# A change to a kernel

A Trainium2 kernel in raw Bass. Each change is traced through the code before it is run; then its result is given, and at the end why.

## The inputs

From the reference program:

~~~python
D_MODEL = 1024
BATCH = 1
SEQ = 512
DEPTH = 2
DEC_BATCH = 8
DEC_SEQ = 4
PAST_LEN = 2048
PAGE_SIZE = 128
N_HEADS = 8
N_KV_HEADS = 2
HEAD_DIM = D_MODEL // N_HEADS
KV_GROUP = N_HEADS // N_KV_HEADS
ROT_DIM = HEAD_DIM // 4
IDX_HEADS = 8
IDX_DIM = 64
IDX_ROT = IDX_DIM // 4
TOPK_MAX = 256
CONV_CH = D_MODEL
CONV_W = 3
D_FF = 4 * D_MODEL
N_META = 16
ROPE_THETA = 500000.0
QBLK = 128
LN_EPS = 1e-5
ALPHA = (2 * DEPTH) ** 0.25
BETA = (8 * DEPTH) ** -0.25
Q_W = N_HEADS * HEAD_DIM
KV_W = N_KV_HEADS * HEAD_DIM
IQ_W = IDX_HEADS * IDX_DIM
SPLITS = (Q_W, KV_W, KV_W, IQ_W, IDX_DIM, IDX_HEADS, CONV_CH, CONV_CH, CONV_CH, D_MODEL, D_MODEL)
P_TOTAL = Q_W + 2 * KV_W + IQ_W + IDX_DIM + IDX_HEADS + 3 * CONV_CH + 2 * D_MODEL
kernel_name = 'dsa_shortconv_gated_hybrid_step'
_drawn_inputs = setup_inputs
def setup_inputs(seed: int = 0) -> dict:
    key = jax.random.key(seed)
    ks = jax.random.split(key, 24)
    n_pages = PAST_LEN // PAGE_SIZE
    n_pool = (DEC_BATCH * n_pages * 5) // 4
    f32 = jnp.float32
    nrm = lambda k, s: jax.random.normal(k, s, f32)
    perm = jax.random.permutation(ks[0], n_pool)[:DEC_BATCH * n_pages]
    return {
        'x_prompt': nrm(ks[1], (BATCH, SEQ, D_MODEL)),
        'x_sample': nrm(ks[2], (DEC_BATCH, DEC_SEQ, D_MODEL)),
        'cache_k': nrm(ks[3], (DEPTH, n_pool, PAGE_SIZE, N_KV_HEADS, HEAD_DIM)),
        'cache_v': nrm(ks[4], (DEPTH, n_pool, PAGE_SIZE, N_KV_HEADS, HEAD_DIM)),
        'cache_idx_k': nrm(ks[5], (DEPTH, n_pool, PAGE_SIZE, IDX_DIM)),
        'state_conv': nrm(ks[6], (DEPTH, DEC_BATCH, CONV_W - 1, CONV_CH)),
        'page_table': perm.reshape(DEC_BATCH, n_pages).astype(jnp.int32),
        'meta_tokens': nrm(ks[7], (N_META, D_MODEL)),
        'w_in': nrm(ks[8], (DEPTH, D_MODEL, P_TOTAL)) * D_MODEL ** -0.5,
        'conv_w': nrm(ks[9], (DEPTH, CONV_W, CONV_CH)) * CONV_W ** -0.5,
        'w_attn_out': nrm(ks[10], (DEPTH, Q_W, D_MODEL)) * Q_W ** -0.5,
        'w_conv_out': nrm(ks[11], (DEPTH, CONV_CH, D_MODEL)) * CONV_CH ** -0.5,
        'w_o': nrm(ks[12], (DEPTH, D_MODEL, D_MODEL)) * (D_MODEL ** -0.5 * BETA),
        'ln1_g': 1.0 + 0.02 * nrm(ks[13], (DEPTH, D_MODEL)),
        'ln1_b': 0.02 * nrm(ks[14], (DEPTH, D_MODEL)),
        'w_up': nrm(ks[15], (DEPTH, D_MODEL, D_FF)) * D_MODEL ** -0.5,
        'w_down': nrm(ks[16], (DEPTH, D_FF, D_MODEL)) * (D_FF ** -0.5 * BETA),
        'ln2_g': 1.0 + 0.02 * nrm(ks[17], (DEPTH, D_MODEL)),
        'ln2_b': 0.02 * nrm(ks[18], (DEPTH, D_MODEL)),
    }
def setup_inputs(seed=0):
    import zlib
    import numpy as np
    out = dict(_drawn_inputs(seed))
    spreads = {}
    factors = {}
    for name, (base, spread) in spreads.items():
        noise = np.random.default_rng([zlib.crc32(name.encode()), seed]).standard_normal(out[name].shape)
        drawn = base * np.exp(spread * noise) if base else spread * noise
        out[name] = __import__('jax').numpy.asarray(drawn.astype(out[name].dtype))
    for name, factor in factors.items():
        out[name] = (out[name] * factor).astype(out[name].dtype)
    return out
~~~

## The kernel

This version passes the check below. Parts that the changes do not touch are left out, as marked.

~~~python
from contextlib import ExitStack, contextmanager
import concourse.bass as bass
from concourse import mybir
F32 = mybir.dt.float32
F32R = mybir.dt.float32r
BF16 = mybir.dt.bfloat16
I32 = mybir.dt.int32
U32 = mybir.dt.uint32
ACT = mybir.ActivationFunctionType
ALU = mybir.AluOpType
AX_X = mybir.AxisListType.X
P = 128
DM = 1024
KC = DM // P
DEPTH = 2
SEQ, N_META = 512, 16
RP = SEQ + N_META
NB, NS = 8, 4
RS = NB * NS
R = RP + RS
RH = R // 2
HEADS, KVH, HD = 8, 2, 128
GRP = HEADS // KVH
IH, ID = 8, 64
ROT, IDX_ROT = HD // 4, ID // 4
HEAD_LINKS = 16
KV_W = KVH * HD
PAST, PAGE = 2048, 128
NPG = PAST // PAGE
TPP = PAST // P
KEYS_S = PAST + RS
# ... lines 32 to 47 left out
TILES = [(0, 128), (128, 128), (256, 128), (384, 128), (512, 16), (528, 32)]
PTILES = TILES[:5]
KW = [min(c + 128, RP) for c, _ in PTILES]
USES = (73, 72)
SLOT_USES = (62, 62, 6, 5, 5, 5)
PAIR_USES = 60
READY, HIDDEN = 56, 38
QH, GA, GATES, CONV, GB, AO, WO, MLP = -1, 0, 1, 4, 5, 6, 7, 8
P1_SLOT, P1_SLOT_USE = (2, 3, 4, 5, 0, 1, 2, 4, 5), (0, 0, 0, 0, 0, 0, 1, 1, 1)
ORDER = (4, 0, 1, 2, 3)
def phase_use(s, ph):
    return (9, 8)[s] + 4 * ph
def slot_use(ph):
    return 5 + 4 * ph
def gate_use(k, hh, i):
    n = 3 * hh + k
    return n % 2, i * 3 + (phase_use(n % 2, GATES) + n // 2)
def gate_slot_use(k, hh, i):
    return i * 3 + (slot_use(GATES) + (3 * hh + k) // 2)
JOBS = ([(0, 0), (0, 1), (0, 4), (0, 2), (0, 3)] + [(c, r) for c in (1, 2, 3) for r in range(4)]
# ... lines 68 to 73 stand in the diff
    return 512 * (j % 2)
# ... lines 75 to 80 stand in the diff
    eng.sem_inc(started, 1)
class Chain:
    def __init__(self, eng, sem, started):
        self.eng, self.sem, self.started, self.base, self.k = eng, sem, started, 0, 0
    def link(self, ins, alone=False):
        ins.then_inc(self.sem, 1)
        self.k += 1
        self.eng.wait_ge(self.sem, self.base + self.k)
        if alone:
            apart(self.eng, self.started)
    def wait(self, behind=0):
# ... lines 92 to 105 left out
def trunk_program(nc, a):
    with ExitStack() as ctx:
        def sb(name, shape, dt):
            return ctx.enter_context(nc.sbuf_tensor(name, shape, dt))
# ... lines 110 to 113 left out
        def at(name, shape, dt, off):
            return nc.alloc_sbuf_tensor_at(name, shape, dt, offset=off)
        BIG = KC * R * 4
        X = sb("X", [P, KC, R], F32)
        off_axh, off_axl, off_ahh, off_ahl = (arena(n, BIG) for n in ("r_axh", "r_axl", "r_ahh", "r_ahl"))
        AXh, AXl = at("AXh", [P, KC, R], F32R, off_axh), at("AXl", [P, KC, R], F32R, off_axl)
        AHh, AHl = at("AHh", [P, KC, R], F32R, off_ahh), at("AHl", [P, KC, R], F32R, off_ahl)
        KVB = [[at(f"KVB{s}{b4}", [P, 4, KV_W], F32, o + 4096 * b4) for b4 in range(4)]
               for s, o in enumerate((off_ahh, off_ahl + 1536))]
        assert off_ahl == off_ahh + BIG
# ... lines 124 to 130 stand in the diff
        RSTD = at("RSTD", [P, R], F32, off_q + 4 * R)
        XS, SS = at("XS", [P, R], F32, off_q + 8 * R), at("SS", [P, R], F32, off_q + 12 * R)
        off_sg = arena("r_sg", BIG)
# ... lines 134 to 140 stand in the diff
        for r in range(1, 5):
            TK.append(at(f"TK{r}", [P, KW[r]], F32, o))
            o += 4 * KW[r]
# ... lines 144 to 152 stand in the diff
        QCOS, QSIN = at("QCOS", [32, R], F32, off_u + 4480), at("QSIN", [32, R], F32, off_u + 6720)
        KI, KD = at("KI", [P, R], F32, off_u + 8960), at("KD", [P, R], F32, off_u + 11200)
        KDl = at("KDl", [P, R], F32R, off_u + 11200)
        QS = at("QS", [P, NB, IH, NS], F32, off_u + 13440)
        PP = [at(f"PP{i}", [P, RP], F32, off_u + 4576 + 2112 * i) for i in range(2)]
        PPT = [at(f"PPT{i}", [P, 512], F32, off_u + 8800 + 2048 * i) for i in range(2)]
        QT = at("QT", [P, KVH, GRP * 16], F32, off_u + 12896)
        BLK = at("BLK", [P, P], F32, off_u + 13408)
        bs = at("bs", [P, 16], F32, off_u + 13920)
        MS = at("MS", [RS, KEYS_S], BF16, off_u)
        QP = at("QP", [P, NB, KVH, HEADS, NS], F32, off_u + 4160)
        KTR = [at(f"KTR{i}", [P, 512], F32, off_u + 6208 + 2048 * i) for i in range(4)]
        MT = [at(f"MT{i}", [P, R], F32, off_u + 2240 * i) for i in range(4)]
        NAT = [at(f"NAT{i}", [P, DM], F32, off_u + 4096 * i) for i in range(2)]
        ST = [sb(f"ST{s}", [P, KC, P], F32) for s in range(2)]
        WH = [sb(f"WH{s}", [P, KC, P], F32R) for s in range(2)]
# ... lines 169 to 172 left out
        KT = sb("KT", [P, KVH, R], F32)
        VN = sb("VN", [P, 6, KV_W], F32)
        off_m = arena("r_m", 2 * sum(KW[1:]) + 4 * KEYS_S)
        MP, o = [None], off_m
        for r in range(1, 5):
            MP.append(at(f"MP{r}", [P, KW[r]], BF16, o))
            o += 2 * KW[r]
        TKX, ZK = at("TKX", [P, 544], F32, o), at("ZK", [P, 544], F32, o + 2176)
        JK = at("JK", [P, 544], BF16, o + 4352)
        PS_S = at("PS_S", [P, KEYS_S], F32, off_m)
        O_S = at("O_S", [P, KV_W], F32, off_m + 8320)
# ... lines 184 to 190 stand in the diff
        WKN = at("WKN", [P, 6, ID + IH], F32, off_w)
        CSN = at("CSN", [P, 2, P], F32, off_w)
        ident = sb("ident", [P, P], F32)
        identb = sb("identb", [P, P], BF16)
        repb = sb("repb", [16, GRP * 16], BF16)
# ... lines 196 to 214 left out
        eps, one = sb("eps", [P, 1], F32), sb("one", [P, 1], F32)
        PS = [ctx.enter_context(nc.psum_tensor(f"PS{s}", [P, 2, 512], F32)) for s in range(2)]
        PB = ctx.enter_context(nc.psum_tensor("PB", [P, 4, 512], F32))
        HALF = [PS[i // 2][:, i % 2, 0:RH] for i in range(4)]
        def k_bank(t):
# ... lines 220 to 225 stand in the diff
            return PS[t % 2] if t < 4 else PB[:, 2 * (t - 4):2 * (t - 4) + 2, :]
        def x_rows(t, hb):
            return x_banks(t)[:, hb, :].rearrange("p (c r) -> p c r", r=P)[:, :, 0:XT[t][1]]
        def sem(name):
            return ctx.enter_context(nc.semaphore(name))
        loaded = [sem(f"loaded{s}") for s in range(2)]
        hi_done = [sem(f"hi_done{s}") for s in range(2)]
        lo_done = [sem(f"lo_done{s}") for s in range(2)]
        mm_done = [sem(f"mm_done{s}") for s in range(6)]
        half_mm, half_ea, half_ed, v1_ev = sem("half_mm"), sem("half_ea"), sem("half_ed"), sem("v1_ev")
        hid_ready = sem("hid_ready")
        evac_done = [sem(f"evac_done{s}") for s in range(2)]
        started = sem("started")
        a_ready = sem("a_ready")
        dve_own = sem("dve_own")
# ... lines 241 to 244 left out
        ki_ready, kv_ready, q_ready = sem("ki_ready"), sem("kv_ready"), sem("q_ready")
        qi_split = sem("qi_split")
        ki_t, ki_e, wi_mm, wib_ready = sem("ki_t"), sem("ki_e"), sem("wi_mm"), sem("wib_ready")
        kv_t, kv_e = sem("kv_t"), sem("kv_e")
        out_small = sem("out_small")
        out_k, out_v = [sem(f"out_k{i}") for i in range(2)], sem("out_v")
        sc_mm, sc_relu, sc_acc = sem("sc_mm"), sem("sc_relu"), sem("sc_acc")
        kit_t, kit_e, ss_step, ss_mm, ss_relu = (sem("kit_t"), sem("kit_e"), sem("ss_step"), sem("ss_mm"),
                                                 sem("ss_relu"))
# ... lines 254 to 256 left out
        inv_done = sem("inv_done")
# ... lines 258 to 284 left out
        def _(sp):
            def load(s, n, src):
                sp.wait_ge(lo_done[s], n + 1)
# ... lines 288 to 306 left out
            for l in range(DEPTH):
                def use(s, n):
                    return l * USES[s] + n
# ... lines 310 to 350 left out
        def _(pool):
# ... lines 352 to 452 left out
        def _(pe):
            for s in range(6):
                pe.sem_inc(mm_done[s], 1)
            def products(out, slot, hi, lo, k, r0, r1):
                for x, y in ((WH[slot], hi), (WL[slot], hi), (WH[slot], lo)):
                    mm = pe.matmul(out, x[:, k, :], y[:, k, r0:r1], start=(k == 0 and y is hi and x is WH[slot]),
                                   stop=(k == KC - 1 and y is lo))
                return mm
            def unit(s, u, e, hi, lo, ready=None, slot=None, out=None, after=a_ready):
                slot, out = s if slot is None else slot, PS[s] if out is None else out
                pe.wait_ge(lo_done[s], u + 2)
                if e is not None:
                    pe.wait_ge(evac_done[s], e + 1)
                for k in range(KC):
                    if ready is not None:
                        pe.wait_ge(after, ready + k)
                    mm = pair_products(out, slot, hi, lo, k)
                mm.then_inc(mm_done[slot], 1)
            def pair_products(out, slot, hi, lo, k):
                for x, y in ((WH[slot], hi), (WL[slot], hi), (WH[slot], lo)):
                    for h in range(2):
                        mm = pe.matmul(out[:, h, 0:RH], x[:, k, :], y[:, k, RH * h:RH * h + RH],
                                       start=(k == 0 and y is hi and x is WH[slot]), stop=(k == KC - 1 and y is lo))
                return mm
            def half_unit(i, s, u, slot, ev, hi, lo, ready=None):
                h = i // 6
                if h == 0:
                    pe.wait_ge(lo_done[s], u + 2)
                if ev is not None:
                    pe.wait_ge(*ev)
                for k in range(KC):
                    if ready is not None:
                        pe.wait_ge(a_ready, ready + k)
                    mm = products(HALF[i % 4], slot, hi, lo, k, RH * h, RH * h + RH)
                if h == 0:
                    mm.then_inc(half_mm, 1)
                else:
                    mm.then_inc(mm_done[slot], 1)
# ... lines 491 to 501 left out
            for t, (c0, n) in enumerate(XT):
# ... lines 503 to 505 left out
                for c in range(KC):
                    tr = pe.transpose(x_banks(t)[:, c // 4, P * (c % 4):P * (c % 4) + n],
                                      XIN[t][0:n, P * c:P * c + P], ident[0:n, 0:n])
                tr.then_inc(setup_t, 1)
            pe.wait_ge(setup_e, 4)
            apart(pe, started)
            for l in range(DEPTH):
                def use(s, n):
                    return l * USES[s] + n
# ... lines 515 to 529 left out
                    pe.transpose(PB[:, 0, 0:112], PALL[0:112, :], ident[0:112, 0:112]).then_inc(params_t, 1)
                for i in range(6, 12):
                    p1_half(i)
                pe.wait_ge(half_ea, l * 24 + 10)
                unit(0, use(0, 3), l * PAIR_USES, AXh, AXl, slot=2)
# ... lines 535 to 544 stand in the diff
                    tr = pe.transpose(PB[0:n, 0, 80 * t:80 * t + 72], KI[0:72, c0:c0 + n], ident[0:72, 0:72])
                tr.then_inc(ki_t, 1)
# ... lines 547 to 556 stand in the diff
                    for h in range(KVH):
                        pe.transpose(PB[0:n, 2 + t % 2, P * h:P * h + P], KT[:, h, c0:c0 + n], ident[:, :])
# ... lines 559 to 623 stand in the diff
                        pe.matmul(PB[32 * b:32 * b + 32, 0, :], WIB[:, g, :], RELU_S[g][:, 512 * b:512 * b + 512],
                                  start=(g == 0), stop=(g == 1))
                for g in range(2):
# ... lines 627 to 636 stand in the diff
                    for _ in range(n):
                        u, k = gate_k[0] // KC, gate_k[0] % KC
                        s = u % 2
                        if k == 0:
                            pe.wait_ge(lo_done[s], use(s, phase_use(s, GATES) + u // 2 + 2))
                            pe.wait_ge(evac_done[s], l * PAIR_USES + slot_use(GATES) + u // 2 + 1)
                        mm = pair_products(PS[s], s, AXh, AXl, k)
                        if k == KC - 1:
                            mm.then_inc(mm_done[s], 1)
                        gate_k[0] += 1
                def p_logits(j):
# ... lines 648 to 655 left out
                    for k0 in range(0, KW[r], 512):
                        k1 = min(k0 + 512, KW[r])
# ... lines 658 to 662 left out
                        mm = pe.matmul(bank, q, KT[:, n, k0:k1], start=False, stop=True)
                    mm.then_inc(lp_mm, 1)
                def p_transposes(j):
# ... lines 666 to 671 left out
                    for kt in range(keys(r)):
                        k1 = min(P, KW[r] - P * kt)
                        tr = pe.transpose(PB[0:k1, 2, m * kt:m * kt + m], PP[j % 2][0:m, P * kt:P * kt + k1],
                                          ident[0:m, 0:m])
                    tr.then_inc(pp_t, 1)
                def p_values(j):
# ... lines 678 to 685 left out
                    for kt in range(keys(r)):
                        k1 = min(P, KW[r] - P * kt)
                        mm = pe.matmul(PB[:, 3, 0:m], VN[0:k1, kt, HD * n:HD * n + HD],
                                       PPT[j % 2][0:k1, m * kt:m * kt + m], start=(kt == 0), stop=(kt == keys(r) - 1))
                    mm.then_inc(op_mm, 1)
# ... lines 691 to 701 left out
                pe.wait_ge(q_ready, l + 1)
# ... lines 703 to 727 left out
                def gb_products(n):
                    for _ in range(n):
                        u, k = gb_k[0] // KC, gb_k[0] % KC
                        s = u % 2
                        if k == 0:
                            pe.wait_ge(lo_done[s], l * USES[s] + phase_use(s, GB) + u // 2 + 2)
                            if u == 0:
                                pe.wait_ge(evac_done[0], l * PAIR_USES + slot_use(GB) + 1)
                            else:
                                pe.wait_ge(evac_done[1 - s], l * PAIR_USES + slot_use(GB) + (u - 1) // 2 + 2)
                        mm = pair_products(PS[0], s, AXh, AXl, k)
# ... lines 739 to 747 left out
                def o_transposes(g):
                    pe.wait_ge(os_e, l * 2 + g + 1)
                    for n in range(KVH):
                        tr = pe.transpose(PB[:, 3, KV_W + P * n:KV_W + P * n + P], O_S[:, HD * n:HD * n + HD], ident[:, :])
                    tr.then_inc(ot_t, 1)
                for g in range(2):
                    def k_transposes(t):
# ... lines 755 to 762 left out
                        for j in range(4):
                            tr = pe.transpose(bank[:, P * j:P * j + P], KVB[c % 2][b4][:, j, HD * n:HD * n + HD], ident[:, :])
# ... lines 765 to 768 left out
                    def logits(q):
# ... lines 770 to 774 left out
                        for b4 in range(4):
                            mm = pe.matmul(PB[32 * b4:32 * b4 + 32, c, :],
# ... lines 777 to 801 left out
                    def pt_transposes(c):
# ... lines 803 to 805 left out
                        for j in range(w):
                            tr = pe.transpose(bank[0:kn, P * j:P * j + P],
                                              PS_S[:, 512 * c + P * j:512 * c + P * j + kn], ident[:, :])
                        tr.then_inc(pt_t, 1)
                    def values(c):
# ... lines 811 to 815 left out
                        for j in range(w):
                            for b4 in range(4):
# ... lines 818 to 821 left out
                                mm = pe.matmul(out_s[32 * b4:32 * b4 + 32, :], pt, vv,
# ... lines 823 to 846 left out
                for h in range(2):
                    for k in range(KC):
# ... lines 849 to 852 left out
                        mm = products(PS[0][:, h, 0:RH], 0, AXh, AXl, k, RH * h, RH * h + RH)
# ... lines 854 to 914 left out
            for t, (c0, n) in enumerate([(16 + P * j, P) for j in range(4)] + [(RP, RS)]):
# ... lines 916 to 922 left out
                for c in range(KC):
                    tr = pe.transpose(PS[t % 2][0:n, c // 4, P * (c % 4):P * (c % 4) + P], X[:, c, c0:c0 + n], ident[:, :])
                tr.then_inc(y_t, 1)
        @block.scalar
        def _(act):
            def high(s, u, slot, w):
                act.wait_ge(loaded[s], u * 16 + 16)
                act.wait_ge(mm_done[slot], w + 1)
                act.copy(WH[slot][:, :, :], ST[s][:, :, :]).then_inc(hi_done[s], 1)
            def halves(dst):
                return dst.rearrange("p (h r) -> p h r", h=2)
            def evac(s, u, w, fn):
                high(s, u + 1, s, w + 1)
                act.wait_ge(mm_done[s], w + 2)
                apart(act, started)
                fn().then_inc(evac_done[s], 1)
# ... lines 939 to 941 left out
            def half_done(l, group, i, slot, w):
                if i < 6:
                    act.wait_ge(half_mm, l * 24 + 6 * group + i + 1)
                else:
                    act.wait_ge(mm_done[slot], l * SLOT_USES[slot] + w + 2)
# ... lines 947 to 952 left out
            def ln_root(q):
                h = q % 2
                act.wait_ge(ln_var, q + 1)
                act.activation(SD[:, RH * h:RH * h + RH], PB[:, 2 * h + 1, 0:RH], ACT.Sqrt, bias=eps[:, 0:1]).then_inc(ln_sd, 1)
            def ln_shift(q, c0, c1):
                h, j = q % 2, q // 2 % 2
                for c in range(c0, c1):
# ... lines 960 to 962 left out
                    act.activation(x, x, ACT.Identity, bias=b).then_inc(ln_aff, 1)
# ... lines 964 to 987 left out
            for l in range(DEPTH):
                def use(s, n):
                    return l * USES[s] + n
                dsts = (QI[:, 0, :], QI[:, 1, :], QI[:, 2, :], QI[:, 3, :], KI[:, :], KT[:, 0, :])
                def p1_half(i):
                    half_done(l, 0, i, P1_SLOT[i % 6], 0)
                    h = i // 6
                    act.copy(dsts[i % 6][:, RH * h:RH * h + RH], HALF[i % 4]).then_inc(half_ea, 1)
# ... lines 996 to 1018 left out
                for s in range(2):
                    if s == 1:
                        p1_half(11)
                    high(s, use(s, phase_use(s, QH)), s, l * SLOT_USES[s] + slot_use(QH))
                for s, slot, dst in ((0, 2, KT[:, 1, :]), (1, 4, VT[:, 0, :])):
                    act.wait_ge(mm_done[slot], l * SLOT_USES[slot] + 3)
# ... lines 1025 to 1036 stand in the diff
                act.copy(WKN[0:RS, 5, :], PB[0:RS, 0, 400:472]).then_inc(ki_e, 1)
                act.wait_ge(ki_e, l + 1)
                act.dma_start(a["o_ik"][l:l + 1, 0, 0:512, :].rearrange("o (t p) d -> (o p) t d", p=P),
                              WKN[:, 0:4, 0:ID]).then_inc(out_small, 16)
                act.dma_start(a["o_ik"][l:l + 1, 0, 512:RP, :].rearrange("o p d -> (o p) d"),
# ... lines 1042 to 1047 stand in the diff
                        act.wait_ge(out_k[t % 2], l * 48 + 16 * (t // 2))
                    act.copy(KNS[t % 2][0:n, :], PB[0:n, 2 + t % 2, 0:256])
                    act.copy(VN[0:n, t, :], PB[0:n, 2 + t % 2, 256:512]).then_inc(kv_e, 1)
                    act.wait_ge(kv_e, l * 6 + t + 1)
                    apart(act, started)
                    if t < 5:
                        kd = a["o_k"][l:l + 1, 0, c0:c0 + n].rearrange("o r h d -> (o r) (h d)")
                        vd = a["o_v"][l:l + 1, 0, c0:c0 + n].rearrange("o r h d -> (o r) (h d)")
                    else:
                        kd = a["o_ks"][l:l + 1].rearrange("o b s h d -> (o b s) (h d)")
# ... lines 1058 to 1110 stand in the diff
                act.wait_ge(mp_ready, l + 1)
                apart(act, started)
                for n in range(KVH):
                    e = act.copy(QT[:, n, :].rearrange("p (h s) -> p h s", h=GRP), Q[:, GRP * n:GRP * n + GRP, SEQ:RP])
                e.then_inc(qst_done, 1)
                jobs = l * len(JOBS)
# ... lines 1117 to 1126 left out
                def p_norm(j):
# ... lines 1128 to 1130 left out
                    act.mul(PP[j % 2][0:m, 0:KW[r]], PP[j % 2][0:m, 0:KW[r]], stp[0:m, j % 2, 3:4]).then_inc(pp_norm, 1)
                def p_out(j):
# ... lines 1133 to 1137 left out
                    else:
                        act.copy(Q[:, c, P * r:P * r + P], PB[:, 3, 0:P]).then_inc(op_e, 1)
# ... lines 1140 to 1142 left out
                def gate_h(u):
                    s = u % 2
                    act.wait_ge(mm_done[s], l * SLOT_USES[s] + slot_use(GATES) + u // 2 + 2)
# ... lines 1146 to 1150 left out
                    act.copy(UE[:, 2 + RP:UE_W].rearrange("p (b t) -> p b t", t=6)[:, :, 2:6],
                             PS[s][:, 1, RP - RH:RH].rearrange("p (b t) -> p b t", t=NS)).then_inc(evac_done[s], 1)
# ... lines 1153 to 1166 left out
                act.copy(CSN[0:16, 1, :], PB[0:16, 0, P:2 * P]).then_inc(cso_e, 1)
# ... lines 1168 to 1178 left out
                def gb(u):
                    s = u % 2
                    high(s, use(s, phase_use(s, GB) + u // 2 + 1), s, l * SLOT_USES[s] + slot_use(GB) + u // 2 + 1)
                    act.wait_ge(mm_done[s], l * SLOT_USES[s] + slot_use(GB) + u // 2 + 2)
# ... lines 1183 to 1185 left out
                    act.activation(halves(GE[:, :]), PS[0][:, :, 0:RH], ACT.Exp, scale=-1.0).then_inc(evac_done[s], 1)
                    act.wait_ge(evac_done[s], l * PAIR_USES + slot_use(GB) + u // 2 + 2)
                    act.activation(GE[:, :], GE[:, :], ACT.Identity, bias=one[:, 0:1]).then_inc(inv_done, 1)
                gb(0)
                act.wait_ge(qp_ready, l + 1)
                for g in range(2):
                    def k_copies(t0, t1):
                        for t in range(t0, t1):
# ... lines 1194 to 1198 left out
                            act.copy(KTR[t % 4][:, :], k_bank(t)).then_inc(kt_e, 1)
# ... lines 1200 to 1331 left out
            for t, (c0, n) in enumerate([(16 + P * j, P) for j in range(4)] + [(RP, RS)]):
# ... lines 1333 to 1335 left out
                act.copy(NAT[t % 2][0:n, :], PS[t % 2][0:n].rearrange("p b k -> p (b k)")).then_inc(y_e, 1)
                act.wait_ge(y_e, t + 1)
                dst = a["o_y"][0, P * t:P * t + P, :] if t < 4 else a["o_ys"].rearrange("b s d -> (b s) d")
                act.dma_start(dst, NAT[t % 2][0:n, :]).then_inc(out_y[t % 2], 16)
# ... lines 1340 to 1343 left out
        def apart_drain(eng):
            apart(eng, started)
            return eng.drain()
        @block.vector
        def _(dve):
            own = Chain(dve, dve_own, started)
            for s in range(2):
                dve.sem_inc(evac_done[s], 1)
# ... lines 1352 to 1354 left out
            for t, (c0, n) in enumerate(XT):
                dve.wait_ge(setup_e, t + 1)
                apart(dve, started)
                dve.tensor_tensor(AXl[:, :, c0:c0 + n], X[:, :, c0:c0 + n], AXh[:, :, c0:c0 + n].bitcast(F32),
                                  ALU.subtract).then_inc(setup_l, 1)
                if t in (3, 5):
                    dve.wait_ge(setup_l, t + 1)
                    apart_drain(dve).then_inc(a_ready, KC)
# ... lines 1363 to 1371 left out
            def split(hi, lo, src):
                own.link(dve.tensor_copy(hi, src))
                dve.tensor_tensor(lo, src, hi.bitcast(F32), ALU.subtract).then_inc(a_ready, 1)
            def chunk(t, c):
                return t[:, bass.ds(c, 1), :].rearrange("p o r -> p (o r)")
            def halves(v):
                return v.rearrange("p (h r) -> p h r", h=2)
# ... lines 1379 to 1385 left out
            def ln_squares_sum(q):
# ... lines 1387 to 1390 left out
                dve.tensor_tensor(SS[:, RH * h:RH * h + RH], SQ[:, 0, :], SQ[:, 1, :], ALU.add).then_inc(ln_red, 1)
# ... lines 1392 to 1395 left out
            def ln_scale(q, c0, c1, lows=True):
                h, j = q % 2, q // 2 % 2
                rows = slice(RH * h, RH * h + RH)
                for c in range(c0, c1 + 2 * (c1 == KC)):
# ... lines 1400 to 1402 left out
                    if c > 1 and lows:
                        dve.wait_ge(ln_aff, q * KC + c - 1)
                        dve.tensor_tensor(AXl[:, c - 2, rows], X[:, c - 2, rows], AXh[:, c - 2, rows].bitcast(F32),
                                          ALU.subtract).then_inc(a_ready, 1)
            for l in range(DEPTH):
                def use(s, n):
                    return l * USES[s] + n
# ... lines 1410 to 1425 left out
                for c in range(4):
                    dve.wait_ge(half_ea, l * 24 + max(8, 7 + c))
                    rope(QI[:, c, :], ICOS[:, :], ISIN[:, :], rope_swap(IDX_ROT // 2), ROPE[:, :])
                for hp in range(2):
                    for par in range(2):
                        dve.tensor_copy(QS[ID * hp:ID * hp + ID, :, par::2, :],
                                        QI[ID * par:ID * par + ID, :, RP:R].rearrange("p c (b s) -> p b c s", s=NS))
                dve.wait_ge(half_ea, l * 24 + 11)
# ... lines 1434 to 1439 stand in the diff
                    else:
# ... lines 1441 to 1461 stand in the diff
                dve.wait_ge(wi_mm, l + 1)
                dve.tensor_copy(SCT[:, :], PB[:, 1, P:2 * P])
                for g in range(2):
                    e = dve.scalar_tensor_tensor(WIB[:, g, :], PB[:, 1, 0:RS], SC_WI, pick[:, g, :], ALU.mult, ALU.mult)
                e.then_inc(wib_ready, 1)
                j = 0
                for r in range(1, 5):
                    c0, n = PTILES[r]
                    for h in range(IH):
                        dve.wait_ge(sc_relu, l * 32 + j + 1)
                        if j > 0:
                            dve.wait_ge(sc_acc, l * 32 + j)
                        w = WKN[0:n, r, ID + h:ID + h + 1]
                        if h == 0:
                            e = dve.tensor_scalar(TK[r][0:n, :], RELU_P[j % 2][0:n, 0:KW[r]], w, None, ALU.mult)
                        else:
# ... lines 1478 to 1484 stand in the diff
                    e = dve.scalar_tensor_tensor(TK[r][0:n, P * r:P * r + n], caus[0:n, 0:n], NEG_KEY,
                                                 TK[r][0:n, P * r:P * r + n], ALU.mult, ALU.add)
                own.link(e)
                with own.fori(TOPK_P // 8, 8):
                    for r in range(1, 5):
                        n = PTILES[r][1]
                        own.wait(behind=3)
                        own.count(dve.max(top[0:n, r - 1, :], TK[r][0:n, :]))
                    for r in range(1, 5):
                        n = PTILES[r][1]
# ... lines 1495 to 1497 left out
                dve.wait_ge(kv_e, l * 6 + 6)
# ... lines 1499 to 1853 left out
~~~

## The check

Each version is built for the chip and then run in the instruction-level simulator with its race detector on. The run must end, and the outputs must be finite and agree with the reference within bounds. A version can fail by a data race, a semaphore race, a deadlock, NaN or inf, wrong values, a read of memory that it has not written, or a refusal by the build. The simulator fills memory that was never written with NaN and refuses most reads of bytes that still belong to an earlier tile.

## Change 1, to the kernel above

~~~diff
--- before.py
+++ after.py
@@ -68,6 +68,7 @@
         + [(4, 0), (4, 4), (4, 1), (4, 2), (4, 3)] + [(c, r) for c in (5, 6, 7) for r in range(4)])
 ROWS = (P, P, P, P, GRP * 16)
 FILL = [(3, 3 if j % 3 < 2 and j < 33 else 2) for j in range(len(JOBS))]
+GA_FILL = (2,) * 26 + (6, 6)
 STEPS = 45
 WIDE = 4 * 544
 def job_col(j):
@@ -75,6 +76,8 @@
 def gates_done(j):
     done = [sum(a + b for a, b in FILL[:i]) // KC for i in (j, j + 1)]
     return range(done[0], done[1])
+def ga_done(i):
+    return range(sum(GA_FILL[:i]) // KC, sum(GA_FILL[:i + 1]) // KC)
 def keys(r):
     return (KW[r] + P - 1) // P
 def apart(eng, started):
@@ -124,7 +127,6 @@
         GE = at("GE", [P, R], F32, off_ahh + 16384)
         XIN = [at(f"XIN{t}", [P, DM], F32, off_ahh + 4096 * t) for t in range(6)]
         IKB = [at(f"IKB{g}", [P, 4, TPP, ID], F32, o) for g, o in enumerate((off_ahh, off_ahl))]
-        RELU_S = [at(f"RELU_S{g}", [P, KEYS_S], F32, o) for g, o in enumerate((off_ahh, off_ahl))]
         off_q = arena("r_q", BIG)
         Q = at("Q", [P, KC, R], F32, off_q)
         SD = at("SD", [P, R], F32, off_q)
@@ -134,7 +136,6 @@
         SG = at("SG", [P, KC, R], F32, off_sg)
         QI = at("QI", [P, 4, R], F32, off_sg)
         QIl = at("QIl", [P, 4, R], F32R, off_sg)
-        KIT = [at(f"KIT{i}", [P, 512], F32, off_sg + 4 * 4 * R + i * 2048) for i in range(4)]
         off_bb = arena("r_bb", BIG)
         BB = at("BB", [P, KC, R], F32, off_bb)
         TK, o = [None], off_bb
@@ -144,9 +145,11 @@
         KNS = [at(f"KNS{i}", [P, KV_W], F32, o + 1024 * i) for i in range(2)]
         RELU_P = [at(f"RELU_P{i}", [P, RP], F32, o + 2048 + 2112 * i) for i in range(2)]
         ROPE = at("ROPE", [P, R], F32, o + 2048 + 4224)
+        KIT = [at(f"KIT{i}", [P, 512], F32, o + 2048 * (i + 1)) for i in range(4)]
         assert off_bb + 8192 <= o + 2048 + 4224
         KDh = at("KDh", [P, RP], F32R, o + 2048 + 4224 + 4 * R)
         off_u = arena("r_u", 14528)
+        RELU_S = [at(f"RELU_S{g}", [P, KEYS_S], F32, o) for g, o in enumerate((off_u, off_ahh))]
         UE = at("UE", [P, UE_W], F32, off_u)
         CY = at("CY", [P, R], F32, off_u + 2336)
         ICOS, ISIN = at("ICOS", [P, R], F32, off_u), at("ISIN", [P, R], F32, off_u + 2240)
@@ -184,7 +187,7 @@
         VT = at("VT", [P, KVH, R], F32, off_m)
         PALL = at("PALL", [P, P], F32, off_m + 1024)
         SCN = at("SCN", [P, P], F32, off_m + 2 * 4 * R)
-        QIh = [at(f"QIh{c}", [P, RP], F32R, off_m + (8 * R + 4 * P + 4 * RP * c if c < 3 else 0)) for c in range(4)]
+        QIh = [at(f"QIh{c}", [P, RP], F32R, off_m + 8 * R + 4 * P + 4 * RP * c if c < 3 else off_u) for c in range(4)]
         SELF = at("SELF", [RS, 2, P], F32, off_m)
         SQ = at("SQ", [P, KC, RH], F32, off_m)
         off_w = arena("r_w", 6 * (ID + IH) * 4)
@@ -220,6 +223,8 @@
             return (PS[1][:, 0, :], PS[1][:, 1, :], PB[:, 2, :])[t % 3] if t < 16 else PS[1][:, 1 - t % 2, :]
         def pt_bank(c):
             return PB[:, c, :] if c < 3 else PS[1][:, c - 3, :]
+        def sc_bank(j):
+            return 2 - 2 * (j % 2)
         V1 = PB[:, 2:4, 0:RH]
         XT = [(0, 16)] + [(16 + P * j, P) for j in range(4)] + [(RP, RS)]
         def x_banks(t):
@@ -535,10 +540,22 @@
                 pe.wait_ge(half_ea, l * 24 + 12)
                 unit(1, use(1, 3), l * PAIR_USES, AXh, AXl, slot=4)
                 unit(0, use(0, 4), None, AXh, AXl, slot=5, out=PB[:, 2:4, :])
-                apart(pe, started)
-                with pe.Fori(0, 4) as i:
-                    for s in range(2):
-                        unit(s, l * USES[s] + i + phase_use(s, QH), l * PAIR_USES + i + slot_use(QH), AXh, AXl)
+                def column_chunks(ph):
+                    at_k = [0]
+                    def go(n):
+                        for _ in range(n):
+                            u, k = at_k[0] // KC, at_k[0] % KC
+                            s = u % 2
+                            if k == 0:
+                                pe.wait_ge(lo_done[s], use(s, phase_use(s, ph) + u // 2 + 2))
+                                pe.wait_ge(evac_done[s], l * PAIR_USES + slot_use(ph) + u // 2 + 1)
+                            mm = pair_products(PS[s], s, AXh, AXl, k)
+                            if k == KC - 1:
+                                mm.then_inc(mm_done[s], 1)
+                            at_k[0] += 1
+                    return go
+                q_chunks, ga_chunks = column_chunks(QH), column_chunks(GA)
+                q_chunks(KC)
                 pe.wait_ge(ki_ready, l + 1)
                 apart(pe, started)
                 for t, (c0, n) in enumerate(TILES):
@@ -547,10 +564,36 @@
                 pe.matmul(PB[:, 1, 0:RS], expand[ID:ID + IH, :], KI[ID:ID + IH, RP:R], start=True, stop=True)
                 pe.wait_ge(state_in, l * 16 + 16)
                 pe.transpose(PB[:, 1, P:2 * P], SCN[:, :], ident[:, :]).then_inc(wi_mm, 1)
+                pe.wait_ge(qi_split, l + 1)
+                pe.wait_ge(v1_ev, l + 1)
+                j = 0
+                for r in range(1, 5):
+                    c0, n = PTILES[r]
+                    for h in range(IH):
+                        if j >= 2:
+                            pe.wait_ge(sc_relu, l * 32 + j - 1)
+                            apart(pe, started)
+                        if j == 1:
+                            pe.wait_ge(ki_e, l + 1)
+                            pe.wait_ge(wib_ready, l + 1)
+                            apart(pe, started)
+                        hp = slice(ID * (h % 2), ID * (h % 2) + ID)
+                        for k0 in range(0, KW[r], 512):
+                            k1 = min(k0 + 512, KW[r])
+                            for i, (x, y) in enumerate(((QIh[h // 2], KDh), (QIl[:, h // 2], KDh), (QIh[h // 2], KDl))):
+                                mm = pe.matmul(PB[0:n, sc_bank(j) + k0 // 512, 0:k1 - k0], x[hp, c0:c0 + n], y[hp, k0:k1],
+                                               start=(i == 0), stop=(i == 2))
+                        mm.then_inc(sc_mm, 1)
+                        if j < 28:
+                            q_chunks(2)
+                        else:
+                            ga_chunks(GA_FILL[j - 28])
+                        j += 1
                 pe.wait_ge(kv_ready, l + 1)
                 for s in range(2):
                     pe.wait_ge(evac_done[s], l * PAIR_USES + 2)
-                pe.wait_ge(v1_ev, l + 1)
+                pe.wait_ge(sc_relu, l * 32 + 32)
+                apart(pe, started)
                 for t, (c0, n) in enumerate(TILES):
                     if t >= 2:
                         pe.wait_ge(kv_e, l * 6 + t - 1)
@@ -559,65 +602,44 @@
                         tr = pe.transpose(PB[0:n, 2 + t % 2, 256 + P * h:256 + P * h + P], VT[:, h, c0:c0 + n],
                                           ident[:, :])
                     tr.then_inc(kv_t, 1)
-                pe.wait_ge(qi_split, l * 2 + 1)
-                for s in range(2):
-                    pe.wait_ge(evac_done[s], l * PAIR_USES + slot_use(GA) + 1)
-                j = 0
-                for r in range(1, 5):
-                    c0, n = PTILES[r]
-                    for h in range(IH):
-                        if j >= 2:
-                            pe.wait_ge(sc_relu, l * 32 + j - 1)
-                            apart(pe, started)
-                        if j == 6:
-                            pe.wait_ge(qi_split, l * 2 + 2)
-                            apart(pe, started)
-                        hp = slice(ID * (h % 2), ID * (h % 2) + ID)
-                        for k0 in range(0, KW[r], 512):
-                            k1 = min(k0 + 512, KW[r])
-                            for i, (x, y) in enumerate(((QIh[h // 2], KDh), (QIl[:, h // 2], KDh), (QIh[h // 2], KDl))):
-                                mm = pe.matmul(PS[j % 2][0:n, k0 // 512, 0:k1 - k0], x[hp, c0:c0 + n], y[hp, k0:k1],
-                                               start=(i == 0), stop=(i == 2))
-                        mm.then_inc(sc_mm, 1)
-                        j += 1
+                    ga_chunks(GA_FILL[4 + t])
                 pe.wait_ge(ik_in, (l + 1) * (16 * NB))
-                pe.wait_ge(ki_e, l + 1)
-                pe.wait_ge(wib_ready, l + 1)
-                pe.wait_ge(kv_e, l * 6 + 6)
-                pe.wait_ge(sc_relu, l * 32 + 32)
                 def ik_transposes(t):
                     g, jh, j = t // 8, t // 4 % 2, t % 4
-                    if t >= 4:
-                        pe.wait_ge(kit_e, l * 16 + t - 3)
+                    if t >= 2:
+                        pe.wait_ge(kit_e, l * 16 + t - 1)
                     for i in range(4):
                         tok = 8 * jh + 2 * i
-                        tr = pe.transpose(PB[:, j, P * i:P * i + P],
+                        tr = pe.transpose(PB[:, t % 2, P * i:P * i + P],
                                           IKB[g][:, j, tok:tok + 2, :].rearrange("p t d -> p (t d)"), ident[:, :])
                     tr.then_inc(kit_t, 1)
-                for t in range(4):
-                    ik_transposes(t)
-                for q in range(4):
-                    g, jh = q // 2, q % 2
+                def ik_scores(q):
+                    g = q // 2
                     pe.wait_ge(kit_e, l * 16 + 4 * q + 4)
+                    if q == 0:
+                        pe.wait_ge(kv_e, l * 6 + 6)
+                    else:
+                        pe.wait_ge(ss_relu, l * 5 + q)
                     apart(pe, started)
-                    if q == 2:
-                        pe.wait_ge(ss_relu, l * 3 + 1)
-                        apart(pe, started)
                     for par in range(2):
                         for j in range(4):
-                            mm = pe.matmul(PS[par][32 * j:32 * j + 32, jh, :],
+                            mm = pe.matmul(PB[32 * j:32 * j + 32, 2 + par, :],
                                            QS[ID * par:ID * par + ID, 4 * g + j].rearrange("p h s -> p (h s)"),
                                            KIT[j][ID * par:ID * par + ID, :], start=True, stop=True)
                     mm.then_inc(ss_step, 1)
-                    if q < 3:
-                        for t in range(4 * q + 4, 4 * q + 8):
-                            ik_transposes(t)
+                for t in range(16):
+                    ik_transposes(t)
+                    ga_chunks(GA_FILL[10 + t])
+                    if t % 4 == 0 and t > 0:
+                        ik_scores(t // 4 - 1)
+                ik_scores(3)
                 for b in range(NB):
                     b4 = 32 * (b % 4)
                     mm = pe.matmul(PB[b4:b4 + 32, 0, 32 * (b // 4):32 * (b // 4) + 32],
                                    QS[0:ID, b].rearrange("p h s -> p (h s)"), KD[0:ID, RP:R], start=True, stop=True)
                 mm.then_inc(ss_mm, 1)
-                pe.wait_ge(ss_relu, l * 3 + 3)
+                ga_chunks(GA_FILL[26])
+                pe.wait_ge(ss_relu, l * 5 + 5)
                 apart(pe, started)
                 for g in range(2):
                     for b in range(4):
@@ -627,10 +649,7 @@
                     mm = pe.matmul(PB[0:RS, 1, 0:RS], WIB[:, g, :], RELU_S[g][:, PAST:KEYS_S],
                                    start=(g == 0), stop=(g == 1))
                 mm.then_inc(w_mm, 1)
-                apart(pe, started)
-                with pe.Fori(0, 4) as i:
-                    for s in range(2):
-                        unit(s, l * USES[s] + i + phase_use(s, GA), l * PAIR_USES + i + slot_use(GA), AXh, AXl)
+                ga_chunks(GA_FILL[27])
                 jobs = l * len(JOBS)
                 gate_k = [0]
                 def gate_products(n):
@@ -1025,12 +1044,18 @@
                     act.copy(halves(dst), PS[s][:, :, 0:RH]).then_inc(evac_done[s], 1)
                 act.wait_ge(mm_done[5], l * SLOT_USES[5] + 3)
                 act.copy(halves(VT[:, 1, :]), V1).then_inc(v1_ev, 1)
-                apart(act, started)
-                with act.Fori(0, 4) as i:
-                    for s in range(2):
-                        evac(s, l * USES[s] + i + phase_use(s, QH), l * SLOT_USES[s] + i + slot_use(QH),
-                             lambda: act.copy(halves(Q[:, bass.ds(i * 2 + s, 1), :].rearrange("p o r -> p (o r)")),
-                                              PS[s][:, :, 0:RH]))
+                def q_evac(u):
+                    s, i = u % 2, u // 2
+                    evac(s, l * USES[s] + i + phase_use(s, QH), l * SLOT_USES[s] + i + slot_use(QH),
+                         lambda: act.copy(halves(Q[:, u, :]), PS[s][:, :, 0:RH]))
+                def ga_evac(u):
+                    s, i = u % 2, u // 2
+                    evac(s, l * USES[s] + i + phase_use(s, GA), l * SLOT_USES[s] + i + slot_use(GA),
+                         lambda: act.activation(halves(SG[:, u, :]), PS[s][:, :, 0:RH], ACT.Exp, scale=-1.0))
+                    act.wait_ge(evac_done[s], l * PAIR_USES + i + slot_use(GA) + 2)
+                    apart(act, started)
+                    act.activation(SG[:, u, :], SG[:, u, :], ACT.Identity, bias=one[:, 0:1]).then_inc(inv_done, 1)
+                q_evac(0)
                 act.wait_ge(ki_t, l + 1)
                 act.copy(WKN[:, 0:4, :], PB[:, 0, 0:320].rearrange("p (t d) -> p t d", t=4)[:, :, 0:72])
                 act.copy(WKN[0:16, 4, :], PB[0:16, 0, 320:392])
@@ -1042,6 +1067,22 @@
                               WKN[0:16, 4, 0:ID]).then_inc(out_small, 16)
                 act.dma_start(a["o_iks"][l:l + 1].rearrange("o b s d -> (o b s) d"),
                               WKN[0:RS, 5, 0:ID]).then_inc(out_small, 16)
+                j = 0
+                for r in range(1, 5):
+                    n = PTILES[r][1]
+                    for h in range(IH):
+                        act.wait_ge(sc_mm, l * 32 + j + 1)
+                        if j >= 2:
+                            act.wait_ge(sc_acc, l * 32 + j - 1)
+                        act.activation(RELU_P[j % 2][0:n, 0:KW[r]],
+                                       PB[0:n, sc_bank(j):sc_bank(j) + 2].rearrange("p b k -> p (b k)")[:, 0:KW[r]],
+                                       ACT.Relu).then_inc(sc_relu, 1)
+                        if j % 4 == 3 and j < 28:
+                            q_evac(j // 4 + 1)
+                        if j >= 28:
+                            for u in ga_done(j - 28):
+                                ga_evac(u)
+                        j += 1
                 for t, (c0, n) in enumerate(TILES):
                     act.wait_ge(kv_t, l * 6 + t + 1)
                     if t >= 2:
@@ -1058,53 +1099,39 @@
                         vd = a["o_vs"][l:l + 1].rearrange("o b s h d -> (o b s) (h d)")
                     act.dma_start(kd, KNS[t % 2][0:n, :]).then_inc(out_k[t % 2], 16)
                     act.dma_start(vd, VN[0:n, t, :]).then_inc(out_v, 16)
+                    for u in ga_done(4 + t):
+                        ga_evac(u)
+                def relu_scores(q):
+                    act.wait_ge(ss_step, l * 4 + q + 1)
+                    for par in range(2):
+                        k0 = 1024 * par + 512 * (q % 2)
+                        e = act.activation(RELU_S[q // 2][:, k0:k0 + 512], PB[:, 2 + par, :], ACT.Relu)
+                    e.then_inc(ss_relu, 1)
                 act.wait_ge(q_ready, l + 1)
-                j = 0
-                for r in range(1, 5):
-                    n = PTILES[r][1]
-                    for h in range(IH):
-                        act.wait_ge(sc_mm, l * 32 + j + 1)
-                        if j >= 2:
-                            act.wait_ge(sc_acc, l * 32 + j - 1)
-                        act.activation(RELU_P[j % 2][0:n, 0:KW[r]],
-                                       PS[j % 2][0:n].rearrange("p b k -> p (b k)")[:, 0:KW[r]],
-                                       ACT.Relu).then_inc(sc_relu, 1)
-                        j += 1
-                def relu_group(g):
-                    act.wait_ge(ss_step, l * 4 + 2 * g + 2)
-                    for par in range(2):
-                        e = act.activation(RELU_S[g][:, 1024 * par:1024 * par + 1024],
-                                           PS[par][:, :, :].rearrange("p j t -> p (j t)"), ACT.Relu)
-                    e.then_inc(ss_relu, 1)
+                act.wait_ge(sc_acc, l * 32 + 32)
+                apart(act, started)
                 for t in range(16):
                     act.wait_ge(kit_t, l * 16 + t + 1)
                     if t >= 4:
                         act.wait_ge(ss_step, l * 4 + t // 4)
-                    act.copy(KIT[t % 4][:, :], PB[:, t % 4, :]).then_inc(kit_e, 1)
-                    if t == 11:
-                        relu_group(0)
-                relu_group(1)
+                    act.copy(KIT[t % 4][:, :], PB[:, t % 2, :]).then_inc(kit_e, 1)
+                    if t % 4 == 0 and t > 0:
+                        relu_scores(t // 4 - 1)
+                    for u in ga_done(10 + t):
+                        ga_evac(u)
+                relu_scores(3)
                 act.wait_ge(ss_mm, l + 1)
                 for g in range(2):
                     e = act.activation(RELU_S[g][:, PAST:KEYS_S], PB[:, 0, RS * g:RS * g + RS], ACT.Relu)
                 e.then_inc(ss_relu, 1)
+                for u in ga_done(26):
+                    ga_evac(u)
                 act.wait_ge(w_mm, l + 1)
                 act.copy(TKX[:, 0:512], PB[:, 0, :]).then_inc(tks_past, 1)
                 act.dma_start(ZK[:, :], a["c_kidx"]).then_inc(blk_in, 16)
                 act.dma_start(BLK[:, :], a["c_blk"]).then_inc(blk_in, 16)
-                def plus_one(s, e, dst, c):
-                    act.wait_ge(evac_done[s], e + 2)
-                    apart(act, started)
-                    v = dst[:, bass.ds(c, 1), :].rearrange("p o r -> p (o r)")
-                    act.activation(v, v, ACT.Identity, bias=one[:, 0:1]).then_inc(inv_done, 1)
-                def minus_exp(s, u, w, dst, c):
-                    evac(s, u, w, lambda: act.activation(halves(dst[:, bass.ds(c, 1), :].rearrange("p o r -> p (o r)")),
-                                                         PS[s][:, :, 0:RH], ACT.Exp, scale=-1.0))
-                apart(act, started)
-                with act.Fori(0, 4) as i:
-                    for s in range(2):
-                        minus_exp(s, l * USES[s] + i + phase_use(s, GA), l * SLOT_USES[s] + i + slot_use(GA), SG, i * 2 + s)
-                        plus_one(s, l * PAIR_USES + i + slot_use(GA), SG, i * 2 + s)
+                for u in ga_done(27):
+                    ga_evac(u)
                 act.wait_ge(ue_init, l + 1)
                 act.wait_ge(out_k[0], l * 48 + 48)
                 act.wait_ge(out_k[1], l * 48 + 48)
@@ -1434,6 +1461,13 @@
                 rope(KI[0:ID, :], ICOS[0:ID, :], ISIN[0:ID, :], rope_swap(IDX_ROT // 2), ROPE[0:ID, :])
                 dve.tensor_copy(KD[0:ID, :], KI[0:ID, :])
                 dve.tensor_copy(KD[ID:P, :], KI[0:ID, :]).then_inc(ki_ready, 1)
+                def in_parts(hi, lo, v):
+                    own.link(dve.tensor_copy(hi, v))
+                    return dve.tensor_tensor(lo, v, hi.bitcast(F32), ALU.subtract)
+                in_parts(KDh[:, :], KDl[:, 0:RP], KD[:, 0:RP])
+                for c in range(4):
+                    e = in_parts(QIh[c][:, :], QIl[:, c, 0:RP], QI[:, c, 0:RP])
+                e.then_inc(qi_split, 1)
                 for h in range(KVH):
                     if h == 0:
                         dve.wait_ge(half_ea, l * 24 + 12)
@@ -1441,21 +1475,11 @@
                         dve.wait_ge(evac_done[0], l * PAIR_USES + 2)
                     rope(KT[0:32, h, :], QCOS[:, :], QSIN[:, :], rope_swap(ROT // 2), ROPE[0:32, :])
                 apart_drain(dve).then_inc(kv_ready, 1)
-                def in_parts(hi, lo, v):
-                    own.link(dve.tensor_copy(hi, v))
-                    return dve.tensor_tensor(lo, v, hi.bitcast(F32), ALU.subtract)
-                in_parts(KDh[:, :], KDl[:, 0:RP], KD[:, 0:RP])
-                for c in range(3):
-                    e = in_parts(QIh[c][:, :], QIl[:, c, 0:RP], QI[:, c, 0:RP])
-                e.then_inc(qi_split, 1)
-                for c in range(KC):
+                def q_rope(c):
                     s = c % 2
                     dve.wait_ge(evac_done[s], l * PAIR_USES + slot_use(QH) + c // 2 + 2)
                     rope(Q[0:32, c, :], QCOS[:, :], QSIN[:, :], rope_swap(ROT // 2), ROPE[0:32, :])
-                apart_drain(dve).then_inc(q_ready, 1)
-                dve.wait_ge(kv_e, l * 6 + 6)
-                apart(dve, started)
-                in_parts(QIh[3][:, :], QIl[:, 3, 0:RP], QI[:, 3, 0:RP]).then_inc(qi_split, 1)
+                q_rope(0)
                 dve.wait_ge(ki_e, l + 1)
                 dve.tensor_scalar(WKN[:, 1:4, ID:ID + IH], WKN[:, 1:4, ID:ID + IH], SC_WI, None, ALU.mult)
                 own.link(dve.tensor_scalar(WKN[0:16, 4, ID:ID + IH], WKN[0:16, 4, ID:ID + IH], SC_WI, None, ALU.mult))
@@ -1478,7 +1502,10 @@
                             e = dve.scalar_tensor_tensor(TK[r][0:n, :], RELU_P[j % 2][0:n, 0:KW[r]], w, TK[r][0:n, :],
                                                          ALU.mult, ALU.add)
                         e.then_inc(sc_acc, 1)
+                        if j % 4 == 1 and j > 1:
+                            q_rope(j // 4)
                         j += 1
+                apart_drain(dve).then_inc(q_ready, 1)
                 dve.wait_ge(sc_acc, l * 32 + 32)
                 for r in range(1, 5):
                     n = PTILES[r][1]
~~~

### Trace

**Step 1. The hunks in order.**
- `GA_FILL`, `ga_done`: schedule of GA products, 28 entries.
- `RELU_S` moves from `off_ahh, off_ahl` to `off_u, off_ahh`; `KIT` from `r_sg` to `r_bb`; `QIh[3]` from `off_m` to `off_u`.
- `sc_bank(j)`: PB banks 2,3 for even j, 0,1 for odd j.
- PE: Q and GA units become `column_chunks`, mixed into prompt scores, kv transposes and index transposes; `qi_split` goes from 2 to 1 per layer, `ss_relu` from 3 to 5; index transposes use PB 0,1 and sample scores PB 2,3.
- ACT: `q_evac`, `ga_evac`, `relu_scores` take over from the loops.
- - DVE: `in_parts` moves ahead of the KT ropes; the Q ropes after the first move into the score loop.

**Step 2. Chunk counts.** `GA_FILL` sums to 26·2+12 = 64 = 8 units of `KC`. Its indices are j-28 (0..3), 4+t (4..9), 10+t (10..25), then 26 and 27, so all are used once. Q has `q_chunks(KC)` plus 28·2 = 64. The counts agree.

**Step 3. Can Q and GA deadlock?** Unit 1 of Q ends at j=3; ACT runs `q_evac(1)` after relu 3. Unit 3 starts at j=8 and needs `q_evac(1)`. Unit 7 ends at j=27, where ACT calls `q_evac(7)`. DVE calls `q_rope(1)` at j=5 and `q_rope(7)` at j=29, each after its evacuation in ACT's order. GA unit 0 ends at index 3 (j=31), unit 1 at index 7 (kv t=3), unit 2 at index 11 (ik t=1), unit 5 at index 23 (t=13). Index 26 covers chunks 52 to 58, so unit 6 ends there; unit 7 ends at 27, after `w_mm`, and ACT waits `w_mm` before `ga_done(27)`. No cycle shows. Pool's and SP's order is left out.

**Step 4. PSUM banks.** j=0 takes banks 2,3 after `pe.wait_ge(v1_ev, l + 1)`. j=1 takes 0,1 after `ki_e` and `wib_ready`, the last readers of those banks. j≥2 waits `sc_relu` l·32+j-1, so relu j-2 is finished. The kv transposes wait `sc_relu` 32. `ik_transposes(t)` waits `kit_e` t-1, which means copies 0..t-2 are done, so its bank is free. `ik_scores(0)` waits all six `kv_e`; later ones wait `ss_relu` l·5+q. At t=4 ACT waits `ss_step` 1, and PE issues `ik_scores(0)` after transposes 4, needing only `kit_e` 4 and the six `kv_e`. `ik_scores(3)` waits `kit_e` 16 before bank 0 takes the self scores. Row halves 0:64 and 64:128 go to different banks in both score loops; the Trainium skill's PSUM page says that different row tiles cannot access the same bank at the same time. The banks hold up.

**Step 5. Moved buffers.** `KW[1:]` sums to 1680, so `o` = off_bb+6720. `KIT` spans o+2048..o+10240, over `RELU_P`, `ROPE` and most of `KDh` (o+8512..o+10624); its end, off_bb+16960, is below 17920. ACT writes it after `q_ready` and `sc_acc` 32, and ACT itself has waited for `sc_mm` 32, so ropes, accumulations and PE reads of `KDh` are over. `KNS` ends at o+2048, so its outgoing DMAs are untouched.

`RELU_S[0]` spans off_u..off_u+8320, over the rope tables and `QIh[3]` but below `KI` at 8960. The same waits protect it. `RELU_S[1]` over `IKB[0]` is written by `relu_scores(2)` at t=12, after the transposes of group 0. Some writers of `UE` at `off_u` are left out, so that overlap stays undecided.

`SG[:, 0, :]` overwrites `QIl[:, 0]`: `ga_evac(0)` runs after relu 31, which waited for `sc_mm` 32.

**Step 6. `QIh[3]` over `ICOS`.** It is written after the KI rope, the last printed user of `ICOS`, on the same engine. The three `own.link` waits in the preceding `in_parts` calls come after that rope, so its reads are over.

**Step 7. The moved `in_parts` and its neighbours.** Does the first read find its operand complete? The order on DVE is now:
`dve.tensor_copy(KD[0:ID, :], KI[0:ID, :])`
`dve.tensor_copy(KD[ID:P, :], KI[0:ID, :]).then_inc(ki_ready, 1)`
then `in_parts(KDh[:, :], KDl[:, 0:RP], KD[:, 0:RP])`, whose first instruction is `dve.tensor_copy(hi, v)` reading `KD[:, 0:RP]` on all 128 partitions.

The second copy increments `ki_ready`, but DVE does not wait on it; the printed waiter is PE. `own.link` waits after the hi copy, not before. Nothing printed stands between the write of `KD` and its read: the definition of `in_parts` emits no instruction.

In the old order the two KT ropes, their waits on `half_ea` and `evac_done`, and `apart_drain(dve).then_inc(kv_ready, 1)` came between. The `own.link` waits in the ropes and the drain each closed the dependency, and the move took them away.

Does queue order on one engine suffice? The Trainium skill's VectorE page says that the flush between operations does not make a same-engine read-after-write safe: a copy reading the tail of what the preceding instruction wrote can see stale data, and a semaphore or an intervening operation is needed. The second `KD` copy directly precedes the read. The kernel follows that rule elsewhere: `own.link` stands between hi and lo, and `dve.wait_ge(sc_acc, l * 32 + j)` precedes each accumulation into `TK`.

The edge is therefore unordered for `KD[ID:P, 0:RP]`, and for `KD[0:ID]` too, as neither copy is waited for.

**Step 8. The rest of that block.** The lo subtraction overwrites `KD` in place after the link. The `QI` splits follow that link, so the earlier ropes are complete. `qi_split` fires on the last subtraction; the earlier lo writes precede it on the same queue, with later links between. `QS` was copied from `QI`'s sample columns, which the splits leave alone. No second fault appears here.

**Step 9. Weighing.** Schedules, counts, banks and printed aliases close by named waits. The one open edge is the read of `KD` straight after its copies, present in layer 0 on every schedule and met before any score. The race detector is expected to report it at `in_parts(KDh...)`. The unseen writers of `UE` and the Pool order are lesser doubts. The forecast is a data race.

Verdict before the run: it fails with a data race (chance of passing: 14 in 100).

### Result

The version failed with a data race.

~~~text
RaceCondition: Single-core race (core 0)
READ(KD_102) without proper synchronization with prior op WRITE(KD_102) which is DVE instruction #41, but this READ is only synchronized with DVE instructions through #40.
Prior Instruction I-19237 : DVE TensorCopy wait:S[dve_own]>=18 out=[dt.float32@KD_102_set:[[560, 64], [1, 560]]] in=[dt.float32@KI_101_set:[[560, 64], [1, 560]]] 
Current Instruction I-19239 : DVE TensorCopy out=[dt.float32r@KDh_92_set:[[528, 128], [1, 528]]] in=[dt.float32@KD_102_set:[[560, 128], [1, 528]]]  update:S[dve_own]++1
~~~

## Trying a fix

Step 7 found this fault. The read of `KD_102` is the first `tensor_copy` of `in_parts`, I-19239. It is synchronized only through #40, while #41, I-19237, is the first `KD` copy. The repair must wait for both copies; `ki_ready`, raised by the second, already marks their completion.

~~~diff
--- before.py
+++ after.py
@@ -1462,4 +1462,5 @@
                 dve.tensor_copy(KD[0:ID, :], KI[0:ID, :])
                 dve.tensor_copy(KD[ID:P, :], KI[0:ID, :]).then_inc(ki_ready, 1)
+                dve.wait_ge(ki_ready, l + 1)
                 def in_parts(hi, lo, v):
                     own.link(dve.tensor_copy(hi, v))
~~~

The second copy raises `ki_ready` to l + 1, and the first copy precedes it on the in-order queue, so the wait covers both halves of `KD`. The awaited increment is already issued, so the wait adds no cycle, count or byte. The remaining risk is a fault hidden behind this one: the moved `RELU_S[0]` over `UE`, some writers of which are left out, or a left-out wait on `ss_relu` or `qi_split`. These doubts weigh moderately. Chance of passing: 76 in 100.

The patched version passed the check.

The run confirms that one DVE wait on `ki_ready` removes the race and that no other fault hides behind it in the check; the patched version was not run on a chip. The patch cures the fault. Splitting the `QI` chunks before `KD` would likely order the read too, through their links; no run tested that.

## Why change 1 failed

The rule comes from the message: a DVE read needs synchronization with the DVE write behind it, and queue order is not credited. Before the change, the KT ropes and `apart_drain(dve).then_inc(kv_ready, 1)` lay between the `KD` copies and the split. An increment of `ki_ready` that only PE awaits does not order this read on DVE.

On a chip (not run) harm is unlikely. The VectorE page warns that the flush does not make a same-engine read-after-write safe, but its held model has an instruction start only after all earlier Vector instructions finish when its output's start quadrant differs from the last one's. Here the outputs start at partitions 0, 64 and 0, so the second copy and the reader are both held. That page calls this a model.

The trace in hindsight. Step 7 decided the case: it names the unwaited `KD` copies, the reader and the removed drain, and it includes `KD[0:ID]`. Step 6 is false in "The three `own.link` waits in the preceding `in_parts` calls": four calls precede the write of `QIh[3]` (`KDh` and c = 0, 1, 2), so four links; its conclusion stands. Step 3's "Index 26 covers chunks 52 to 58" is loose: counted from zero the six chunks are 52 to 57, and unit 6 still ends there. Step 7 applied the read-after-write warning without the held rule of the same page, which bears on the chip but not on the checker. The doubts of steps 5 and 9 about `UE` and Pool rested on left-out lines; the patched version keeps those arrangements and the simulator accepts them.

To carry over. When a block moves up behind its producers on the same engine, list the waits and drains it used to follow. For each operand, find a wait or drain on that engine that still covers the producer; a semaphore wait may be on the producer itself or on a later compute instruction of the same in-order queue. An increment that only another engine awaits does not serve by itself.
